# A change to a kernel

A Trainium2 kernel in Tile. Each change is traced through the code before it is run; then its result is given, and at the end why.

## The inputs

From the reference program:

~~~python
D_MODEL = 1024
BATCH = 1
SEQ = 256
DEPTH = 1
MEM_LEN = 256
D_CONV = D_MODEL
CONV_KERNEL = 31
D_SHORT = D_MODEL
SHORT_KERNEL = 3
D_POOL = D_MODEL
POOL_WINDOWS = (2, 4, 8, 16)
N_POOL_GROUPS = 4
POOL_GROUP = D_POOL // N_POOL_GROUPS
N_BRANCHES = 3
D_IN_PROJ = 2 * D_CONV + 3 * D_SHORT + D_POOL + N_BRANCHES * D_MODEL
N_XHEADS = 4
XHEAD_DIM = D_MODEL // N_XHEADS
N_EXPERTS = 32
TOP_K = 4
D_EXPERT = D_MODEL
SWIGLU_LIMIT = 7.0
SWIGLU_ALPHA = 1.702
EXPERT_BLOCK = 128
DEEPNORM_ALPHA = float((2 * DEPTH) ** 0.25)
DEEPNORM_BETA = float((8 * DEPTH) ** -0.25)
LN_EPS = 1e-5
kernel_name = "hybrid_conv_pool_xattn_moe_deepnorm"
~~~

The reference program's inputs, by name, type and shape:

~~~text
x: float32 [1, 256, 1024]
mem: float32 [1, 256, 1024]
mem_ln_g: float32 [1024]
mem_ln_b: float32 [1024]
w_in: float32 [1, 1024, 9216]
b_in: float32 [1, 9216]
conv_a_w: float32 [1, 31, 1024]
conv_a_b: float32 [1, 1024]
ln_a_g: float32 [1, 1024]
ln_a_b: float32 [1, 1024]
w_a_out: float32 [1, 1024, 1024]
b_a_out: float32 [1, 1024]
conv_b_w: float32 [1, 3, 1024]
w_b_out: float32 [1, 1024, 1024]
pool_w: float32 [1, 4, 256, 256]
pool_scale: float32 [1, 1024]
w_mix_out: float32 [1, 1024, 1024]
ln1_g: float32 [1, 1024]
ln1_b: float32 [1, 1024]
w_xq: float32 [1, 1024, 1024]
w_xk: float32 [1, 1024, 1024]
w_xv: float32 [1, 1024, 1024]
w_xo: float32 [1, 1024, 1024]
ln2_g: float32 [1, 1024]
ln2_b: float32 [1, 1024]
router_w: float32 [1, 1024, 32]
router_b: float32 [1, 32]
w_gu: float32 [1, 32, 1024, 2048]
b_gu: float32 [1, 32, 2048]
w_down: float32 [1, 32, 1024, 1024]
b_down: float32 [1, 32, 1024]
ln3_g: float32 [1, 1024]
ln3_b: float32 [1, 1024]
~~~

## The kernel

This version passes the check below. Parts that the changes do not touch are left out, as marked.

~~~python
from contextlib import ExitStack
from collections import deque
import numpy as np
import concourse.bass as bass
import concourse.tile as tile
from concourse import mybir
from concourse.bass import ds
from concourse._compat import with_exitstack
FP = mybir.dt.float32
FR = mybir.dt.float32r
BF = mybir.dt.bfloat16
I32 = mybir.dt.int32
AF = mybir.ActivationFunctionType
OP = mybir.AluOpType
AX = mybir.AxisListType.X
PSUM = bass.MemoryType.PSUM
D = 1024
T = 256
NE = 32
TAPS = 31
# ... lines 21 to 26 left out
PC = {}
_n = 0
for _name, _w in (("b_in", 72), ("conv_a", 8 * TAPS), ("conv_a_b", 8), ("ln_a_g", 8), ("ln_a_b", 8),
                  ("b_a_out", 8), ("conv_b", 24), ("pool_scale", 8), ("inv", 64), ("mem_g", 8), ("mem_b", 8),
# ... lines 31 to 37 left out
def dense_order():
# ... lines 39 to 42 left out
    for i in range(8):
        o += [("in", 24 + i), ("in", 32 + i), ("in", 16 + i)]
        if i in POOL_AFTER:
            o.append(("pool", POOL_AFTER.index(i)))
# ... lines 47 to 50 left out
    o += [("xk", i) for i in range(8)]
    o += [("a_out", i) for i in range(8)]
    o += [("mix", (kp, h)) for h in range(2) for kp in range(4)]
    o += [("xv", (kp, 1)) for kp in range(4)]
    o += [("xq", i) for i in range(8)]
    o += [("xo", (0, 0)), ("xo", (0, 1)), ("xo", (1, 0)), ("xo", (1, 1)),
          ("xo", (2, 0)), ("xo", (3, 0)), ("xo", (2, 1)), ("xo", (3, 1))]
    return o
ORDER = dense_order()
NU = len(ORDER)
NATIVE = {u for u, (k, a) in enumerate(ORDER) if k in ("xk", "xv") or (k == "in" and a in NATIVE_IN)}
RA, RE, RB = 5, 4, 12
UW = 2048
NR = RA + RE + RB
NW = NE * 12
RING_AT = tuple(range(28, 28 + 4 * 2 * RA, 4)) + tuple(range(106, 106 + 3 * 2 * RE, 3))
SLACK = 4
AHEAD = 4
# ... lines 69 to 119 stand in the diff
    LOOK = 2
    def load(u):
        raw[u] = dp.tile([128, D], FP, name="raw", tag="raw", bufs=3)
        SP.dma_start(out=raw[u], in_=wd[u])
    x_lo = slot(0, [128, 8, T], FR, "x_lo")
    aconv = slot(1, [128, 8, T], FP, "aconv")
    bu_hi = slot(2, [128, 8, T], FR, "bu_hi")
    K = slot(3, [128, 8, T], FP, "K")
    pool1 = slot(4, [128, 2, 4, T], FR, "pool1")
    x_hi = slot(5, [128, 8, T], FR, "x_hi")
    bu_lo = slot(6, [128, 8, T], FR, "bu_lo")
    pool0 = slot(7, [128, 2, 4, T], FR, "pool0")
    pooled = [pool0, pool1]
    memT = slot(8, [128, 8, T], FP, "memT")
    x_raw = ep.tile([128, 8, T], FP, name="x_raw", tag="x_raw")
    cprod = ep.tile([128, 8, T], FP, name="cprod")
    pieces = (slice(0, 2), slice(2, 5), slice(5, 8))
    SP.dma_start(out=x_raw[:, pieces[0]], in_=xT[:, pieces[0]])
    load(0)
    SP.dma_start(out=x_raw[:, pieces[1]], in_=xT[:, pieces[1]])
    SP.dma_start(out=x_raw[:, pieces[2]], in_=xT[:, pieces[2]])
    load(1)
    pt = perm.tile([128, NPAR], FP, name="par")
    SP.dma_start(out=pt[:, :NPAR1], in_=par[:, :NPAR1])
    load(2)
    memn = ep.tile([128, 2, D], FP, name="memn", tag="e1")
    def mem_load():
        SP.dma_start(out=memn, in_=mem.rearrange("(c p) d -> p c d", p=128))
    def pc(name, j, n=1):
        return pt[:, PC[name] + j:PC[name] + j + n]
    jp = dp.tile([128, 128], I32, name="jp", tag="z5")
    POOL.iota(jp, pattern=[[1, 128]], base=0, channel_multiplier=-1)
    ident = perm.tile([128, 128], FP, name="ident")
    DVE.tensor_scalar(ident, jp, 0.0, None, op0=OP.is_equal)
    ones = perm.tile([128, 128], FP, name="ones")
    DVE.memset(ones, 1.0 / D)
    dummy = perm.tile([128, 1], FP, name="dummy")
    eps = perm.tile([128, 1], FP, name="eps")
    DVE.memset(eps, EPS)
    onesb = perm.tile([128, 128], BF, name="onesb")
    DVE.memset(onesb, 1.0)
    below = perm.tile([128, 128], BF, name="below")
    DVE.tensor_scalar(below, jp, 0.0, None, op0=OP.is_gt)
    slots = perm.tile([128, CAP], FP, name="slots")
    POOL.iota(slots, pattern=[[1, CAP]], base=1, channel_multiplier=0, allow_small_or_imprecise_dtypes=True)
    def split(hi, lo, src):
        ACT.activation(hi, src, AF.Copy)
        DVE.tensor_tensor(lo, src, hi, op=OP.subtract)
    pend = []
    def split_late(hi, lo, src):
        pend.append(lambda: split(hi, lo, src))
    def run_pend():
        while pend:
            pend.pop(0)()
    def split_raw(u):
        if u in NATIVE:
            return
        whi[u] = dp.tile([128, D], FR, name="whi", tag="whi", bufs=3)
        wlo[u] = dp.tile([128, D], FR, name="wlo", tag="wlo", bufs=3)
        split(whi[u], wlo[u], raw[u])
    def tmp(name, dt=FP, w=T):
        return dp.tile([128, w], dt, name=name, tag="t1", bufs=6)
    def pd(name="pd"):
        return pp.tile([128, 512], FP, name=name, tag="pd", bufs=5)
    def ptile(name="pt"):
        return pp.tile([128, 512], FP, name=name, tag="pt", bufs=3)
    def mm_ch(u, hi, lo, rw):
        p = pd()[:, :T]
        if u in NATIVE:
            w = raw[u].rearrange("p (k c) -> p k c", k=8)
            for k in range(8):
                PE.matmul(p, w[:, k, :], rw[:, k, :], start=(k == 0), stop=(k == 7))
        else:
            h = whi[u].rearrange("p (k c) -> p k c", k=8)
            l = wlo[u].rearrange("p (k c) -> p k c", k=8)
            for k in range(8):
                PE.matmul(p, h[:, k, :], hi[:, k, :], start=(k == 0), stop=False)
                PE.matmul(p, h[:, k, :], lo[:, k, :], start=False, stop=False)
                PE.matmul(p, l[:, k, :], hi[:, k, :], start=False, stop=(k == 7))
        return p
    def mm_tok(u, acc, hi, lo, rw, kp, first, last):
        for c in range(2):
            for k in range(2):
                kk = 2 * kp + k
                s, e = first and k == 0, last and k == 1
                ts = slice(c * 128, c * 128 + 128)
                ws = slice(k * 512, k * 512 + 512)
                if u in NATIVE:
                    PE.matmul(acc[c], rw[:, kk, ts], raw[u][:, ws], start=s, stop=e)
                else:
                    PE.matmul(acc[c], hi[:, kk, ts], whi[u][:, ws], start=s, stop=False)
                    PE.matmul(acc[c], hi[:, kk, ts], wlo[u][:, ws], start=False, stop=False)
                    PE.matmul(acc[c], lo[:, kk, ts], whi[u][:, ws], start=False, stop=e)
    bg = deque()
    later = {}
    def run_bg(limit):
        while urgent and clock["dve"] < limit:
# ... lines 217 to 227 stand in the diff
        while bg:
            bg.popleft()[0]()
    def bgadd(fn, hold=0):
        bg.append((fn, hold))
    def at(key, fn):
        later.setdefault(key, []).append(fn)
    def ln_rows(pool, j, **kw):
        r = pool.tile([128, 2, D], FP, name=f"rows{j}", **kw)
        for a in range(2):
            POOL.dma_start(out=r[:, a, :], in_=rows[2 * j + a:2 * j + a + 1, :].to_broadcast([128, D]))
        return r
    def ln_tiles(n):
        st = perm.tile([128, 2, 2, 6], FP, name=f"st{n}", tag="ln_st")
        mv = perm.tile([128, 2, 2], FP, name=f"mv{n}", tag="ln_mv")
        rs = perm.tile([128, 3, 2], FP, name=f"rs{n}", tag="ln_rs")
        return st, mv, rs
    def ln_part(t, c, h, st):
        DVE.bn_stats(out=st[:, c, h, :], in_=t[:, c, h * 512:(h + 1) * 512])
    def ln_scale(c, st, mv, rs, shift):
        c0, c1 = (c, c + 1) if c is not None else (0, 2)
        for k in range(c0, c1):
            DVE.bn_aggr(out=mv[:, k, :], in_=st[:, k])
        ACT.activation(rs[:, 0, c0:c1], mv[:, c0:c1, 1], AF.Sqrt, bias=eps)
        DVE.reciprocal(rs[:, 1, c0:c1], rs[:, 0, c0:c1])
        if shift:
            DVE.scalar_tensor_tensor(rs[:, 2, c0:c1], mv[:, c0:c1, 0], -1.0, rs[:, 1, c0:c1],
                                     op0=OP.mult, op1=OP.mult)
    def ln_apply(o, t, c, mv, rs, g, b):
        DVE.scalar_tensor_tensor(t[:, c, :], t[:, c, :], mv[:, c, 0:1], g, op0=OP.subtract, op1=OP.mult)
        DVE.scalar_tensor_tensor(o[:, c, :], t[:, c, :], rs[:, 1, c:c + 1], b, op0=OP.mult, op1=OP.add)
    def ln_unit(o, t, c, mv, rs, act):
        if act:
            ACT.activation(o[:, c, :], t[:, c, :], AF.Identity, scale=rs[:, 1, c:c + 1], bias=rs[:, 2, c:c + 1])
        else:
            DVE.tensor_scalar(o[:, c, :], t[:, c, :], mv[:, c, 0:1], rs[:, 1, c:c + 1],
                              op0=OP.subtract, op1=OP.mult)
    def transposed(src, evac):
        for j in range(4):
            p = ptile("tr").rearrange("p (d t) -> p d t", d=2)
            for c in range(2):
                for d in range(2):
# ... lines 269 to 288 stand in the diff
    prods = {"n": 0}
    def conv_first(i):
        for j in (i, i + 1):
            ACT.activation(aconv[:, j, :], upad[j][:, 0:T], AF.Identity, bias=pc("conv_a_b", j),
                           scale=pc("conv_a", j * TAPS))
    def conv_prod(i, k):
        n = prods["n"]
        prods["n"] += 1
        if n == 0:
            prods["buf"] = [cprod, ep.tile([128, 8, T], FP, name="cprod", tag="x_raw")]
        n %= 8
        t = prods["buf"][n // 4][:, 2 * (n % 4):2 * (n % 4) + 2, :]
        for j in range(2):
            ACT.activation(t[:, j, :], upad[i + j][:, k:k + T], AF.Identity, scale=pc("conv_a", (i + j) * TAPS + k))
        prods[i, k] = t
    def conv_tap(i, k):
        if (i, k) in prods:
# ... lines 306 to 308 left out
        for j in (i, i + 1):
            a = aconv[:, j, :]
            DVE.scalar_tensor_tensor(a, upad[j][:, k:k + T], pc("conv_a", j * TAPS + k), a, op0=OP.mult, op1=OP.add)
    ready, active, plan = deque(), deque(), deque()
    def conv_pair(i):
        ready.append((i, deque(range(TAPS))))
    def conv_plan():
        while len(active) < 2 and ready:
            active.append(ready.popleft())
        if active:
            i, ks = active.popleft()
            k = ks.popleft()
            if k == 0:
                conv_first(i)
            elif clock["act"] < clock["pe"] + ASLACK:
                conv_prod(i, k)
            plan.append((i, k))
            if ks:
                active.append((i, ks))
    def conv_step():
        while len(plan) <= AHEAD and (active or ready):
            conv_plan()
        if not plan:
            return False
        i, k = plan.popleft()
        if k:
            conv_tap(i, k)
        if k == TAPS - 1:
            conv_sum(i)
        return True
    an_hi = an_lo = None
    csum = {}
    def conv_sum(i):
        if i == 0:
            csum["s"] = perm.tile([128, T], FP, name="csum", tag="lgT")
            DVE.tensor_tensor(csum["s"], aconv[:, 0], aconv[:, 1], op=OP.add)
        else:
            for j in range(2):
                DVE.tensor_tensor(csum["s"], csum["s"], aconv[:, i + j], op=OP.add)
    def ln_a():
        nonlocal an_hi, an_lo
        an_hi = slot(5, [128, 8, T], FR, "an_hi")
        an_lo = slot(0, [128, 8, T], FR, "an_lo")
        sq = slot(2, [128, 8, T], FP, "sq")
        box = {}
        def red(src):
            box["p"] = ptile("mean")[:, :T]
            PE.matmul(box["p"], ones, src(), start=True, stop=True)
        def center():
            for h in range(2):
                s = slice(4 * h, 4 * h + 4)
                DVE.tensor_tensor(aconv[:, s], aconv[:, s], box["p"][:, None, :].to_broadcast([128, 4, T]),
                                  op=OP.subtract)
                ACT.activation(sq[:, s], aconv[:, s], AF.Square)
        def tree():
            DVE.tensor_tensor(sq[:, 0:2], sq[:, 0:2], sq[:, 2:4], op=OP.add)
            DVE.tensor_tensor(sq[:, 4:6], sq[:, 4:6], sq[:, 6:8], op=OP.add)
            DVE.tensor_tensor(sq[:, 0:2], sq[:, 0:2], sq[:, 4:6], op=OP.add)
            DVE.tensor_tensor(sq[:, 0], sq[:, 0], sq[:, 1], op=OP.add)
        def fin():
            std = tmp("std")
            ACT.activation(std, box["p"], AF.Sqrt, bias=eps)
            DVE.reciprocal(std, std)
            box["r"] = std
        def quarter(h):
            s = slice(2 * h, 2 * h + 2)
            DVE.tensor_tensor(aconv[:, s], aconv[:, s], box["r"][:, None, :].to_broadcast([128, 2, T]), op=OP.mult)
            for i in range(2 * h, 2 * h + 2):
                ACT.activation(sq[:, i, :], aconv[:, i, :], AF.Sigmoid, bias=pc("ln_a_b", i), scale=pc("ln_a_g", i))
                DVE.tensor_scalar(aconv[:, i, :], aconv[:, i, :], pc("ln_a_g", i), pc("ln_a_b", i),
                                  op0=OP.mult, op1=OP.add)
        def finish(h):
            s = slice(2 * h, 2 * h + 2)
            DVE.tensor_tensor(aconv[:, s], aconv[:, s], sq[:, s], op=OP.mult)
            split(an_hi[:, s], an_lo[:, s], aconv[:, s])
        bgadd(lambda: red(lambda: csum["s"]))
        bgadd(center)
        bgadd(tree, 1)
        bgadd(lambda: red(lambda: sq[:, 0]))
        bgadd(fin)
        bgadd(lambda: quarter(0))
        for h in range(1, 4):
            bgadd(lambda h=h: quarter(h))
            bgadd(lambda h=h: finish(h - 1))
        bgadd(lambda: finish(3))
    PADW = 16
    wpad = [dp.tile([128, 2, PADW + T], FP, name=f"wp{i}", tag=f"z{i}") for i in (0, 1, 2, 5)]
    for t in wpad:
        POOL.memset(t[:, :, :PADW], 0.0)
    m = None
    urgent = deque()
    def flush_urgent():
        while urgent:
            urgent.popleft()()
    def pool_in(c, p):
        g, j = divmod(c, 2)
        cur = wpad[3 * (g % 2)]
        ACT.activation(cur[:, j, PADW:], p, AF.Identity, bias=pc("b_in", 40 + c))
# ... lines 407 to 410 left out
        box = {"src": cur}
        def grow(k, n):
            src, dst = box["src"], wpad[1 + n % 2]
            DVE.tensor_tensor(dst[:, :, PADW:], src[:, :, PADW:], src[:, :, PADW - k:PADW - k + T], op=OP.add)
            box["src"] = dst
        def fin():
            src = box["src"]
            pf = box["pf"] = dp.tile([128, 2, T], FP, name="pf", tag="z4")
            DVE.scalar_tensor_tensor(pf, src[:, :, PADW:], 1.0 / win, cur[:, :, PADW:], op0=OP.mult, op1=OP.subtract)
            inv = pc("inv", g * 16, win)
            DVE.tensor_tensor(pf[:, :, :win], src[:, :, PADW:PADW + win],
# ... lines 422 to 427 left out
        while k < win:
            urgent.append(lambda k=k, n=n: grow(k, n))
            k, n = 2 * k, n + 1
        urgent.append(fin)
        urgent.append(out)
    def mm_pool(u, h):
# ... lines 434 to 436 left out
        for j in range(4):
            p = pd()[:, :T]
            for k in range(2):
                s = (j // 2) * 2 + k
                PE.matmul(p, wh[:, j, k], pooled[h][:, 0, s], start=(k == 0), stop=False)
                PE.matmul(p, wh[:, j, k], pooled[h][:, 1, s], start=False, stop=False)
                PE.matmul(p, wl[:, j, k], pooled[h][:, 0, s], start=False, stop=(k == 1))
            c = 4 * h + j
            ACT.activation(m[:, c, :], p, AF.Identity, scale=pc("pool_scale", c))
    cpt = dp.tile([128, 2, 2 + T], FP, name="cp", tag="z3")
    POOL.memset(cpt[:, :, :2], 0.0)
    hold = {}
    def ev_gate_c(i, p):
        t = tmp("gc")
        ACT.activation(t, p, AF.Identity, bias=pc("b_in", 24 + i))
        hold["gc"] = t
    def ev_v(i, p):
        cv = cpt[:, i % 2, :]
        DVE.scalar_tensor_tensor(cv[:, 2:], p, pc("b_in", 32 + i), hold["gc"], op0=OP.add, op1=OP.mult)
        t = tmp("c3")
        w = lambda k: pc("conv_b", i * 3 + k)
        ACT.activation(t, cv[:, 0:T], AF.Identity, scale=w(0))
        DVE.scalar_tensor_tensor(t, cv[:, 1:1 + T], w(1), t, op0=OP.mult, op1=OP.add)
        DVE.scalar_tensor_tensor(t, cv[:, 2:2 + T], w(2), t, op0=OP.mult, op1=OP.add)
        hold["c3"] = t
    def ev_gate_b(i, p):
        t = tmp("bu")
        DVE.scalar_tensor_tensor(t, p, pc("b_in", 16 + i), hold["c3"], op0=OP.add, op1=OP.mult)
        split_late(bu_hi[:, i, :], bu_lo[:, i, :], t)
    state = {}
    def ev_q(i, p):
        h, j = divmod(i, 2)
        if j == 0:
            state["q", h] = dp.tile([128, 2, T], FP, name="q", tag=f"z{h % 2}")
        ACT.activation(state["q", h][:, j, :], p, AF.Copy, scale=1.0 / 16.0)
    def scores(h):
        q = state["q", h]
        sp = ptile("sc").rearrange("p (c m) -> p c m", c=2)
        for c in range(2):
            for kd in range(2):
                PE.matmul(sp[:, c, :], q[:, kd, c * 128:(c + 1) * 128], K[:, 2 * h + kd, :],
                          start=(kd == 0), stop=(kd == 1))
        mx = dp.tile([128, 4], FP, name="mx", tag="mx", bufs=2)
        DVE.tensor_reduce(out=mx[:, 0:2], in_=sp, axis=AX, op=OP.max, negate=True)
        pr = dp.tile([128, 2, T], FP, name="pr", tag=f"z{2 + h % 2}")
        for c in range(2):
            ACT.activation(pr[:, c, :], sp[:, c, :], AF.Exp, bias=mx[:, c:c + 1], accum_out=mx[:, 2 + c:3 + c])
        DVE.reciprocal(mx[:, 2:4], mx[:, 2:4])
# ... lines 485 to 487 left out
    def prob_t(h):
        p = ptile("prT").rearrange("p (m t) -> p m t", m=2)
        for mc in range(2):
            for c in range(2):
                PE.transpose(p[:, mc, c * 128:(c + 1) * 128], state["pr", h][:, c, mc * 128:(mc + 1) * 128], ident)
        t = dp.tile([128, 2, T], FP, name="prTs", tag=f"z{4 + h % 2}")
        ACT.activation(t, p, AF.Copy)
        state["prT", h] = t
    def pv(h):
        t = state["prT", h]
        p = ptile("pv").rearrange("p (d t) -> p d t", d=2)
        for d in range(2):
            c0 = h * 256 + d * 128
            for mc in range(2):
                PE.matmul(p[:, d, :], state["V"][:, mc, c0:c0 + 128], t[:, mc, :], start=(mc == 0), stop=(mc == 1))
# ... lines 503 to 506 left out
    def router_fold():
# ... lines 508 to 510 left out
        DVE.tensor_tensor(wb, rw, pc("ln2_b", 0, 8)[:, :, None].to_broadcast(sh3), op=OP.mult)
        DVE.tensor_tensor(rw, rw, pc("ln2_g", 0, 8)[:, :, None].to_broadcast(sh3), op=OP.mult)
        for a, src in enumerate((rw, wb)):
            DVE.tensor_reduce(out=sw[:, a, :], in_=src.rearrange("p k e -> p e k"), axis=AX, op=OP.add)
        state["sw"] = sw
    def router_sums():
        p = ptile("sw")[:, :2 * NE].rearrange("p (a e) -> p a e", a=2)
        PE.matmul(p, ones, state["sw"], start=True, stop=True)
        DVE.tensor_scalar(swg[:, 0, :], p[:, 0, :], float(D), None, op0=OP.mult)
        DVE.scalar_tensor_tensor(swg[:, 1, :], p[:, 1, :], float(D), pc("router_b", 0, NE), op0=OP.mult, op1=OP.add)
    def router_half(h):
        x1 = state["x1"]
        if h == 0:
            state["lp"] = ptile("lgT")
        rT = {}
        for j in (2 * h, 2 * h + 1):
            p = pd("tr").rearrange("p (d t) -> p d t", d=2)
            for d in range(2):
                for c in range(2):
                    k = 2 * j + d
                    PE.transpose(p[:, d, c * 128:(c + 1) * 128], x1[:, c, k * 128:(k + 1) * 128], ident)
            rT[j] = dp.tile([128, 2, T], FP, name="rT", tag=f"z{j}")
# ... lines 533 to 536 left out
        for k in range(4 * h, 4 * h + 4):
            PE.matmul(state["lp"][:NE, :T], rw[:, k, :], rT[k // 2][:, k % 2], start=(k == 0), stop=(k == 7))
    def residual(base, acc, h, c):
        s = slice(h * 512, (h + 1) * 512)
        DVE.scalar_tensor_tensor(base[:, c, s], base[:, c, s], ALPHA, acc[c], op0=OP.mult, op1=OP.add)
# ... lines 542 to 547 left out
    def ring_load(n, pool, tag, parts=1):
        ring[n] = pool.tile([128, UW], FP, name="ring", tag=tag)
        w = UW // parts
        return [lambda i=i: SP.dma_start(out=ring[n][:, i * w:(i + 1) * w], in_=wm[n, :, i * w:(i + 1) * w])
                for i in range(parts)]
    def sigm(p, arg, o):
        ACT.activation(o, p, AF.Sigmoid, bias=pc("b_in", arg))
        return o
    def evac(u, kind, arg, p):
        if kind == "in":
            if arg < 8:
                state["pa"] = p
            elif arg < 16:
                i = arg - 8
                sg = sigm(p, arg, tmp("sg"))
                DVE.scalar_tensor_tensor(upad[i][:, TAPS - 1:], state["pa"], pc("b_in", i), sg,
# ... lines 564 to 568 left out
            elif arg < 24:
                ev_gate_b(arg - 16, p)
            elif arg < 32:
                ev_gate_c(arg - 24, p)
            elif arg < 40:
                ev_v(arg - 32, p)
            elif arg < 48:
                pool_in(arg - 40, p)
            elif arg < 56:
                sigm(p, arg, state["sa"][:, arg - 48, :])
            elif arg < 64:
# ... lines 580 to 583 left out
                i = arg - 64
                sg = sigm(p, arg, tmp("sc"))
                DVE.tensor_tensor(m[:, i, :], m[:, i, :], sg, op=OP.mult)
                DVE.tensor_tensor(m[:, i, :], m[:, i, :], state["t"], op=OP.add)
        elif kind == "xk":
            ACT.activation(K[:, arg, :], p, AF.Copy)
        elif kind == "b_out":
            state["yb"] = p
        elif kind == "a_out":
            t = tmp("ya")
            DVE.scalar_tensor_tensor(t, p, pc("b_a_out", arg), state["sa"][:, arg, :], op0=OP.add, op1=OP.mult)
            DVE.tensor_tensor(m[:, arg, :], m[:, arg, :], t, op=OP.add)
            split_late(state["m_hi"][:, arg, :], state["m_lo"][:, arg, :], m[:, arg, :])
        elif kind == "xq":
            ev_q(arg, p)
    operand = {"in": lambda: (x_hi, x_lo, x_raw), "xk": lambda: (None, None, memT),
               "b_out": lambda: (bu_hi, bu_lo, None), "a_out": lambda: (an_hi, an_lo, None),
# ... lines 601 to 607 stand in the diff
            split_raw(u + LOOK)
        run_pend()
        if kind in operand:
# ... lines 611 to 618 stand in the diff
        else:
            kp, h = arg
            if kp == 0:
                state["acc", h] = [pd("acc") for _ in range(2)]
            acc = state["acc", h]
            if kind == "xv":
                if arg == (0, 0):
                    state["V"] = slot(4, [128, 2, D], FP, "V")
                mm_tok(u, acc, None, None, memT, kp, kp == 0, kp == 3)
                if kp == 3:
                    for c in range(2):
                        ACT.activation(state["V"][:, c, h * 512:(h + 1) * 512], acc[c], AF.Copy)
            else:
                hi, lo = (state["m_hi"], state["m_lo"]) if kind == "mix" else (state["o_hi"], state["o_lo"])
                mm_tok(u, acc, hi, lo, None, kp, kp == 0, kp == 3)
                if kp == 3:
                    if h == 0:
                        state["ln"] = ln_tiles(1 if kind == "mix" else 2)
                    for c in range(2):
                        residual(state["x1"], acc, h, c)
# ... lines 639 to 653 stand in the diff
        at(("post", u + 3), lambda h=h: prob_t(h))
        at(("post", u + 4), lambda h=h: pv(h))
    def ln1_tail():
        x1, (st, mv, rs), r = state["x1"], state["ln"], state["rows1"]
        ln_scale(None, st, mv, rs, False)
        for c in range(2):
            ln_apply(x1, x1, c, mv, rs, r[:, 0, :], r[:, 1, :])
    def ln1_transpose():
        hi = slot(1, [128, 8, T], FR, "x1_hi")
        lo = slot(2, [128, 8, T], FR, "x1_lo")
        state["x1_hi"], state["x1_lo"] = hi, lo
        transposed(state["x1"], lambda j, p: split(hi[:, 2 * j:2 * j + 2, :], lo[:, 2 * j:2 * j + 2, :], p))
    at(("post", first["mix", (3, 1)]), ln1_tail)
    at(("post", first["mix", (1, 0)]), router_fold)
    at(("post", first["mix", (3, 0)]), router_sums)
    at(("post", first["xo", (2, 1)]), lambda: router_half(0))
    def rows2_scale():
        ACT.activation(state["rows2"], state["rows2"], AF.Copy, scale=ALPHA)
    at(("post", first["xq", 6]), rows2_scale)
    def preload(func):
        ACT.activation(dummy, eps, func)
    at(("post", first["xo", (3, 0)]), lambda: preload(AF.Sqrt))
    at(("post", first["xq", 0] - 1), ln1_transpose)
    for i, s in enumerate(pieces):
        split(x_hi[:, s], x_lo[:, s], x_raw[:, s])
# ... lines 679 to 681 left out
    for u in range(NU):
# ... lines 683 to 688 left out
        if u == 12:
            SP.dma_start(out=pt[:, NPAR1:], in_=par[:, NPAR1:])
        if (kind, arg) == ("pool", 0):
            m = ep.tile([128, 8, T], FP, name="m", tag="e1")
        if (kind, arg) == ("in", 48):
            state["sa"] = slot(7, [128, 8, T], FP, "sa")
        if (kind, arg) == ("a_out", 0):
            flush_bg()
            state["m_hi"] = slot(2, [128, 8, T], FR, "m_hi")
            state["m_lo"] = slot(6, [128, 8, T], FR, "m_lo")
        if (kind, arg) == ("mix", (0, 0)):
            early.close()
            pools["re"] = ctx.enter_context(tc.tile_pool(name="ringE", bufs=1, side="right", reuse_waits="tile"))
            state["x1"] = slot(7, [128, 2, D], FP, "x1")
            POOL.dma_start(out=state["x1"], in_=xn.rearrange("(c p) d -> p c d", p=128))
            state["rows1"] = ln_rows(bp, 0, tag="b0")
        if (kind, arg) == ("xq", 0):
            state["rows2"] = ln_rows(bp, 1, tag="b8")
# ... lines 707 to 712 stand in the diff
        DVE.bn_aggr(out=mv[:, c, :], in_=st[:, c])
    lgT = perm.tile([NE, T], FP, name="lgT", tag="lgT")
    ACT.activation(rs[:, 0, :], mv[:, :, 1], AF.Sqrt, bias=eps)
    ACT.activation(lgT, state["lp"][:NE, :T], AF.Copy)
    r2 = state["rows2"]
    dense.close()
    pools["rb"] = ctx.enter_context(tc.tile_pool(name="ringB", bufs=1, reuse_waits="tile"))
    mw = ctx.enter_context(tc.tile_pool(name="moew", bufs=1, reuse_waits="tile"))
    mq = ctx.enter_context(tc.tile_pool(name="mpsum", bufs=1, space=PSUM, reuse_waits="tile"))
    def fetch(n, now=True):
        if n < NW and n not in ring:
            todo = ring_load(n, *ring_place(n), 2 if n == NW - 1 else 1)
            if not now:
                return todo
            for f in todo:
                f()
        return []
# ... lines 730 to 734 left out
    DVE.reciprocal(rs[:, 1, :], rs[:, 0, :])
    DVE.scalar_tensor_tensor(rs[:, 2, :], mv[:, :, 0], -1.0, rs[:, 1, :], op0=OP.mult, op1=OP.mult)
    lbase = spare[:, 1]
    for c in range(2):
        DVE.scalar_tensor_tensor(lbase[:, c, :], swg[:, 0, :], rs[:, 2, c:c + 1], swg[:, 1, :], op0=OP.mult, op1=OP.add)
    for c in range(2):
        ln_unit(yn, x1, c, mv, rs, True)
    def misc(name="mi"):
        return mq.tile([128, 512], FP, name=name, tag="mi")
    acc = [[mq.tile([128, 512], FP, name=f"acc{c}{h}") for h in range(2)] for c in range(2)]
    lq = misc("lg")
    for c in range(2):
        PE.transpose(lq[:, c * NE:(c + 1) * NE], lgT[:, c * 128:(c + 1) * 128], ident[:NE, :NE])
    sh = [128, 2, NE]
    def rt(name, dt=FP, shape=None):
        return mw.tile(shape or sh, dt, name=name)
# ... lines 751 to 756 left out
    for t in eqp:
        POOL.memset(t[:, :, :PADE], 0.0)
    for c in range(2):
        DVE.scalar_tensor_tensor(lg[:, c, :], lq[:, c * NE:(c + 1) * NE], rs[:, 1, c:c + 1], lbase[:, c, :],
                                 op0=OP.mult, op1=OP.add)
    m8 = rt("m8", shape=[128, 2, 8])
    for c in range(2):
        DVE.max(out=m8[:, c, :], in_=lg[:, c, :])
    v4 = m8[:, :, 3:4].to_broadcast(sh)
    eq = eqp[0][:, :, PADE:]
    DVE.tensor_tensor(eq, lg, v4, op=OP.is_equal)
    DVE.tensor_tensor(gt, lg, v4, op=OP.is_gt)
    ngm = rt("ngm", shape=[128, 2])
    left = rt("left", shape=[128, 2])
# ... lines 771 to 774 left out
    src, k, n = eqp[0], 1, 0
    while k < NE:
        dst = eqp[1 + n % 2]
        DVE.tensor_tensor(dst[:, :, PADE:], src[:, :, PADE:], src[:, :, PADE - k:PADE - k + NE], op=OP.add)
        between[n]()
        src, k, n = dst, 2 * k, n + 1
    ex = rt("ex")
    for c in range(2):
        ACT.activation(ex[:, c, :], lg[:, c, :], AF.Exp, bias=ngm[:, c:c + 1])
    preload(AF.Sigmoid)
    DVE.tensor_tensor(sel, src[:, :, PADE:], left[:, :, None].to_broadcast(sh), op=OP.is_le)
    DVE.tensor_tensor(sel, sel, eq, op=OP.mult)
    selb = rt("selb", BF)
    DVE.tensor_tensor(selb, sel, gt, op=OP.add)
    pq = misc("pos")
    PE.matmul(pq[:, 0:NE], below, selb[:, 0, :], start=True, stop=True)
    PE.matmul(pq[:, NE:2 * NE], onesb, selb[:, 0, :], start=True, stop=False)
    PE.matmul(pq[:, NE:2 * NE], below, selb[:, 1, :], start=False, stop=True)
    PE.matmul(pq[:, 2 * NE:3 * NE], onesb, selb[:, 0, :], start=True, stop=False)
    PE.matmul(pq[:, 2 * NE:3 * NE], onesb, selb[:, 1, :], start=False, stop=True)
# ... lines 795 to 800 left out
    def finish_routing():
        DVE.tensor_copy(out=cmx, in_=pq[0:1, 2 * NE:3 * NE])
        DVE.tensor_tensor(ex, ex, selb, op=OP.mult)
        DVE.tensor_reduce(out=left, in_=ex, axis=AX, op=OP.add)
        DVE.reciprocal(left, left)
        DVE.tensor_tensor(gates, ex, left[:, :, None].to_broadcast(sh), op=OP.mult)
        DVE.tensor_copy(out=cnt[:, :NE], in_=cmx)
        DVE.tensor_reduce(out=cmx[:, 0:1], in_=cmx, axis=AX, op=OP.max)
        DVE.tensor_copy(out=cnt[:, NE:], in_=cmx[:, 0:1])
    def hpt():
        return mq.tile([128, 512], FP, name="hp", tag="hp", bufs=2)
    def ypt():
        return mq.tile([128, 512], FP, name="yp", tag="yp")
    def onehot(g):
# ... lines 815 to 818 left out
        xg = mw.tile([128, 8, 2 * CAP], FP, name="xg", tag="xg", bufs=2)
        return xg, G
    def gather(xg, G, p, k0, n):
        p = p.rearrange("p (d t) -> p d t", d=4)
        for k in range(k0, k0 + n):
            for c in range(2):
                PE.matmul(p[:, k % 4, :], yn[:, c, k * 128:(k + 1) * 128], G[:, c].rearrange("p a b -> p (a b)"),
                          start=(c == 0), stop=(c == 1))
        for k in range(k0, k0 + n):
            if k % 2 == 0:
                ACT.activation(xg[:, k, :], p[:, k % 4, :], AF.Identity, scale=pc("ln2_g", k), bias=pc("ln2_b", k))
            else:
                DVE.tensor_scalar(xg[:, k, :], p[:, k % 4, :], pc("ln2_g", k), pc("ln2_b", k),
                                  op0=OP.mult, op1=OP.add)
    def spread(g, G):
# ... lines 834 to 837 left out
        for c in range(2):
            PE.transpose(p[:, c, :], Gg[:, c].rearrange("p a b -> p (a b)"), ident)
# ... lines 840 to 842 left out
    def up_part(hp, xs, w, ks):
        wv = w.rearrange("p (k h c) -> p k h c", h=2, c=512)
        for i, kk in enumerate(ks):
            for h in range(2):
                PE.matmul(hp[64 * h:64 * h + 64, :], xs(kk), wv[:, i, h, :], start=(kk == 0), stop=(kk == 7))
    def act_half(hs, bias, act, b):
        hT = misc("hT").rearrange("p (q h t) -> p q h t", q=4, h=2)
        for q in range(4):
            PE.transpose(hT[:, q].rearrange("p a b -> p (a b)"), hs[:, q * 128:(q + 1) * 128], ident)
        hb = mw.tile([128, 4, 2, CAP], FP, name="hb", tag="hb")
        DVE.tensor_tensor(hb, hT, bias.rearrange("p (q h) -> p q h", h=2)[:, :, :, None]
# ... lines 854 to 856 left out
        ACT.activation(sg, hb[:, :, 0, :], AF.Sigmoid, scale=SWISH)
# ... lines 858 to 860 left out
    def down(yp, act, w, fs):
        wv = w.rearrange("p (k h c) -> p k h c", h=2, c=512)
        for i, f in enumerate(fs):
            for h in range(2):
                PE.matmul(yp[64 * h:64 * h + 64, :], act[:, f, :], wv[:, i, h, :], start=(f == 0), stop=(f == 7))
# ... lines 866 to 871 left out
        DVE.tensor_copy(out=ys[po:po + 64, 512:1024], in_=yp[64:128, :])
    def new_ys(name="ys"):
        return mw.tile([128, D], FP, name=name, tag="ys")
    def scatter(GTp, ys, rows_):
        for c in range(2):
            for h in range(2):
                PE.matmul(acc[c][h], GTp[:rows_, c, :], ys[:rows_, h * 512:(h + 1) * 512], start=False, stop=False)
# ... lines 879 to 881 left out
    POOL.dma_start(out=bd, in_=bdn)
    yf = mw.tile([128, D], FP, name="yf", tag="xg", bufs=2)
    yf = [[yf[:, :512], yf[:, 512:]], [mw.tile([128, 512], FP, name="yf", tag=t) for t in ("hb", "hs")]]
    for c, eng in enumerate((POOL, DVE)):
        for h in range(2):
            s = slice(h * 512, (h + 1) * 512)
            eng.tensor_tensor(yf[c][h], yn[:, c, s], r2[:, 0, s], op=OP.mult)
            eng.tensor_tensor(yf[c][h], yf[c][h], r2[:, 1, s], op=OP.add)
    def acc_residual(c):
        for h in range(2):
            PE.matmul(acc[c][h], ident, yf[c][h], start=True, stop=False)
    def acc_bias():
        gp = misc("gT")
        for c in range(2):
            PE.transpose(gp[:NE, c * 128:(c + 1) * 128], gates[:, c, :], ident)
        gT = perm.tile([NE, T], FP, name="gT", tag="lgT")
        ACT.activation(gT, gp[:NE, :T], AF.Copy)
        for c in range(2):
            for h in range(2):
                PE.matmul(acc[c][h], gT[:, c * 128:(c + 1) * 128], bd[:, h * 512:(h + 1) * 512],
                          start=False, stop=False)
    def overflow():
        kw = dict(min_val=0, max_val=T, skip_runtime_bounds_check_because="a count of tokens")
        top = nc.values_load(cnt[0:1, NE:NE + 1], **kw)
        wv = wm.rearrange("(e u) p c -> e u p c", u=12)
        bg = pt[:, PC["b_gu"]:PC["b_gu"] + 512].rearrange("p (e n) -> p e n", e=NE)
# ... lines 908 to 917 left out
        DVE.tensor_copy(out=col[:, 2:4], in_=gates[:, :, ds(e, 1)].rearrange("p c e -> p (c e)"))
        DVE.tensor_copy(out=col[:, 4:20], in_=bg[:, ds(e, 1), :].rearrange("p e n -> p (e n)"))
# ... lines 920 to 1034 left out
    st, mv, rs = ln_tiles(3)
# ... lines 1036 to 1063 left out
def pack(i):
    f = {k: np.asarray(v) for k, v in i.items()}
    x, mem = f["x"][0], f["mem"][0]
    src = {"in": col_units(f["w_in"][0]), "xk": col_units(f["w_xk"][0]), "xq": col_units(f["w_xq"][0]),
# ... lines 1068 to 1073 left out
        pu.append(np.stack(t, axis=1).reshape(128, 1024))
    src["pool"] = pu
    wd = np.stack([src[k][a] for k, a in ORDER])
    xT = np.ascontiguousarray(x.T.reshape(8, 128, T).transpose(1, 0, 2))
# ... lines 1078 to 1080 left out
    wm = np.concatenate([gu, dn], axis=1).reshape(NE * 12, 128, UW)
# ... lines 1082 to 1088 left out
    par = np.concatenate([
# ... lines 1090 to 1096 left out
    rows = np.stack([f["ln1_g"][0], f["ln1_b"][0], f["ln2_g"][0], f["ln2_b"][0],
# ... lines 1098 to 1100 left out
def kernel(**inputs):
# ... lines 1102 to 1104 left out
    arrays, args = {}, []
    for name, a in pack(inputs):
        a = np.ascontiguousarray(a)
        arrays[f"in_{name}"] = a
        args.append(nc.dram_tensor(f"in_{name}", a.shape, mybir.dt.from_np(a.dtype), kind="ExternalInput").ap())
    args.append(nc.dram_tensor("out_0", (T, D), FP, kind="ExternalOutput").ap())
# ... lines 1111 to 1114 left out
~~~

## The check

Each version is built for the chip and then run in the instruction-level simulator with its race detector on. The run must end, and the outputs must be finite and agree with the reference within bounds. A version can fail by a data race, a semaphore race, a deadlock, NaN or inf, wrong values, a read of memory that it has not written, or a refusal by the build. The simulator fills memory that was never written with NaN and refuses most reads of bytes that still belong to an earlier tile. Tile gives a tile its slot at its first write; tiles of one tag take their slots in the order in which the code first writes them, while other ready work may be reordered; a deadlock over slots is found when the kernel is built.

## Change 1, to the kernel above

~~~diff
--- before.py
+++ after.py
@@ -69,51 +69,130 @@
 ASLACK = 0
 EARLY_BG = True
 MEM_AT = 8
-class Paced:
-    def __init__(self, engine, clock, key):
-        self._e, self._c, self._k = engine, clock, key
-    def __getattr__(self, name):
-        f = getattr(self._e, name)
-        def call(*args, **kw):
-            o = kw.get("out", args[0] if args else None)
-            n = 1
-            for x in o.shape[1:]:
-                n *= x
-            if self._k == "pe":
-                rate = n / 2400.0
-                if name == "transpose":
-                    t = rate * 2
-                else:
-                    t = rate if args[1].dtype == FR else 4 * rate
-            elif self._k == "act":
-                t = 0.2 + n / 1400.0
-            else:
-                src = kw.get("in_", args[1] if len(args) > 1 else None)
-                if name in ("bn_stats", "tensor_reduce"):
-                    n = 1
-                    for x in src.shape[1:]:
-                        n *= x
-                fast = name in ("tensor_scalar", "tensor_copy")
-                t = 0.13 + n * (0.00052 if fast else 0.00104)
-            self._c[self._k] += t
-            return f(*args, **kw)
-        return call
+class Plan:
+    HOP = 0.14
+    LOAD = 1.9
+    def __init__(self):
+        self.t = dict.fromkeys(("pe", "dve", "act", "pool", "dma"), 0.0)
+        self.t["dma"] = 1.7
+        self.t["pe"] = 1.0
+        self.home, self.turn, self.seen = {}, {}, {}
+        self.log = []
+        self.on = True
+    def pool(self, pool):
+        plan = self
+        class Pool:
+            def tile(self, shape, dt, *, name, tag=None, **kw):
+                t = pool.tile(shape, dt, name=name, **({} if tag is None else {"tag": tag}), **kw)
+                if tag is not None:
+                    n = plan.turn.get((id(pool), tag), 0)
+                    plan.turn[id(pool), tag] = n + 1
+                    plan.home[t.name] = (id(pool), tag, n % kw.get("bufs", 1))
+                return t
+        return Pool()
+    def engine(self, engine, key):
+        plan = self
+        class Engine:
+            def __getattr__(self, name):
+                f = getattr(engine, name)
+                def call(*args, **kw):
+                    plan.note(key, name, args, kw)
+                    return f(*args, **kw)
+                return call
+        return Engine()
+    def span(self, ap):
+        lo = hi = ap.offset
+        for step, n in ap.ap[1:]:
+            hi += step * (n - 1)
+        return self.home.get(ap.name, ap.name), lo, hi + 1
+    @staticmethod
+    def size(ap):
+        n = 1
+        for x in ap.shape[1:]:
+            n *= x
+        return n
+    def cost(self, key, name, out, ins):
+        n = self.size(out)
+        src = ins[0] if ins else out
+        if key == "dma":
+            return n * out.shape[0] * 4 / 360e3
+        if key == "pe":
+            if name == "transpose":
+                return 2 * max(n, 64) / 2400
+            if ins[1].dtype == FP:
+                return max(4 * n, 2 * n + 512) / 2400 + 0.002
+            return max(n, 128) / 2400 + 0.002
+        if key == "act":
+            ptr = sum(self.size(x) == 1 for x in ins[1:]) > 0
+            return (0.10 if str(src.space) == "SB" else 0.05) + 0.09 * ptr + n / 1200
+        if key == "pool":
+            return 0.1 + n / 450
+        if name in ("bn_stats", "tensor_reduce"):
+            n = self.size(src)
+        if name == "reciprocal":
+            return 0.07 + n / 160
+        fast = name in ("tensor_scalar", "tensor_copy", "memset") and str(src.space) == "SB"
+        return (0.13 if name in ("scalar_tensor_tensor", "tensor_scalar") else 0.07) + n / (1920 if fast else 960)
+    def note(self, key, name, args, kw):
+        if not self.on:
+            return
+        aps = [x for x in (*args, *kw.values()) if hasattr(x, "offset") and hasattr(x, "ap")]
+        out = kw.get("out", args[0] if args else aps[0])
+        ins = [x for x in aps if x is not out]
+        outs = [out]
+        acc = kw.get("accum_out")
+        if acc is not None:
+            outs.append(acc)
+            ins = [x for x in ins if x is not acc]
+        start = self.t[key]
+        for group, hazard in ((ins, (True,)), (outs, (True, False))):
+            for x in group:
+                if str(x.space) not in ("SB", bass.MemoryType.PSUM):
+                    continue
+                h, lo, hi = self.span(x)
+                for a, b, wrote, end, eng in self.seen.get(h, ()):
+                    if a < hi and lo < b and wrote in hazard:
+                        if eng != key:
+                            end += self.HOP
+                        elif key == "dve" and wrote:
+                            end += 0.13
+                        else:
+                            continue
+                        start = max(start, end)
+        far = name == "dma_start"
+        end = start + (1.0 if far and key == "pool" else self.cost(key, name, out, ins))
+        self.t[key] = end
+        self.log.append((key, name, start, end))
+        if far:
+            end += self.LOAD + (key == "pool") * self.size(out) * 512 / 360e3
+        for group, wrote in ((ins, False), (outs, True)):
+            for x in group:
+                if str(x.space) not in ("SB", bass.MemoryType.PSUM):
+                    continue
+                h, lo, hi = self.span(x)
+                old = self.seen.get(h, [])
+                self.seen[h] = [r for r in old if not (lo <= r[0] and r[1] <= hi and (wrote or (not r[2] and r[4] == key)))]
+                self.seen[h].append((lo, hi, wrote, end, key))
 @with_exitstack
-def trunk(ctx, tc, xT, xn, mem, wd, wm, bdn, par, rows, out, upto=None):
+def trunk(ctx, tc, xT, xn, mem, wd, wm, bdn, par, rows, out, debug=None):
     nc = tc.nc
-    clock = {"pe": 6.0, "dve": 4.0, "act": 4.0, "step": 0, "hold": 0}
-    POOL, SP = nc.gpsimd, nc.sync
-    PE, DVE, ACT = (Paced(e, clock, k) for e, k in ((nc.tensor, "pe"), (nc.vector, "dve"), (nc.scalar, "act")))
+    plan_ = Plan()
+    clock = plan_.t
+    pace = {"step": 0, "hold": 0}
+    PE, DVE, ACT, POOL, SP = (plan_.engine(e, k) for e, k in (
+        (nc.tensor, "pe"), (nc.vector, "dve"), (nc.scalar, "act"), (nc.gpsimd, "pool"), (nc.sync, "dma")))
+    if debug is not None:
+        debug.append(plan_)
     ctx.enter_context(tc.manual_schedule())
-    perm = ctx.enter_context(tc.tile_pool(name="perm", bufs=1))
+    perm = plan_.pool(ctx.enter_context(tc.tile_pool(name="perm", bufs=1)))
     ringA = ctx.enter_context(tc.tile_pool(name="ringA", bufs=1))
     dense = ExitStack()
     early = ExitStack()
-    ep = early.enter_context(tc.tile_pool(name="early", bufs=1, side="right"))
-    bp = dense.enter_context(tc.tile_pool(name="big", bufs=1))
+    ep = plan_.pool(early.enter_context(tc.tile_pool(name="early", bufs=1, side="right")))
+    bp = plan_.pool(dense.enter_context(tc.tile_pool(name="big", bufs=1)))
     big = {k: None for k in range(9)}
-    dp = dense.enter_context(tc.tile_pool(name="dense", bufs=1))
-    pp = dense.enter_context(tc.tile_pool(name="dpsum", bufs=1, space=PSUM))
+    dp = plan_.pool(dense.enter_context(tc.tile_pool(name="dense", bufs=1)))
+    pp = plan_.pool(dense.enter_context(tc.tile_pool(name="dpsum", bufs=1, space=PSUM)))
     def slot(k, shape, dt, name):
         return bp.tile(shape, dt, name=name, tag=f"b{k}")
     raw, whi, wlo = {}, {}, {}
@@ -217,11 +296,11 @@
             urgent.popleft()()
         while clock["dve"] < limit and conv_step():
             pass
-        while bg and clock["dve"] < limit and clock["step"] >= clock["hold"]:
+        while bg and clock["dve"] < limit and pace["step"] >= pace["hold"]:
             fn, hold = bg.popleft()
             fn()
             if hold:
-                clock["hold"] = clock["step"] + hold
+                pace["hold"] = pace["step"] + hold
     def flush_bg():
         while conv_step():
             pass
@@ -269,20 +348,38 @@
                     k = 2 * j + d
                     PE.transpose(p[:, d, c * 128:(c + 1) * 128], src[:, c, k * 128:(k + 1) * 128], ident)
             evac(j, p)
-    def mem_norm():
-        st, mv, rs = ln_tiles(0)
-        for c in range(2):
+    def mem_norm(u):
+        st, mv, rs = mem_ln = [perm.tile([128] + list(x.shape[1:]), FP, name=f"mem{i}")
+                               for i, x in enumerate(ln_tiles(0))]
+        def stats(c):
             for h in range(2):
                 ln_part(memn, c, h, st)
-        ln_scale(None, st, mv, rs, True)
+            DVE.bn_aggr(out=mv[:, c, :], in_=st[:, c])
+        def root():
+            ACT.activation(rs[:, 0, :], mv[:, :, 1], AF.Sqrt, bias=eps)
+        def scale():
+            DVE.reciprocal(rs[:, 1, :], rs[:, 0, :])
+            DVE.scalar_tensor_tensor(rs[:, 2, :], mv[:, :, 0], -1.0, rs[:, 1, :], op0=OP.mult, op1=OP.mult)
+        def turn(j):
+            p = ptile("tr").rearrange("p (d t) -> p d t", d=2)
+            for c in range(2):
+                for d in range(2):
+                    k = 2 * j + d
+                    PE.transpose(p[:, d, c * 128:(c + 1) * 128], memn[:, c, k * 128:(k + 1) * 128], ident)
+            def ev():
+                for d in range(2):
+                    k = 2 * j + d
+                    ACT.activation(memT[:, k, :], p[:, d, :], AF.Identity, scale=pc("mem_g", k), bias=pc("mem_b", k))
+            at(("post", u + 12 + j), ev)
+        at(("post", u), mem_load)
+        at(("post", u + 4), lambda: stats(0))
+        at(("post", u + 5), lambda: stats(1))
+        at(("post", u + 7), root)
+        at(("post", u + 8), scale)
         for c in range(2):
-            ln_unit(memn, memn, c, mv, rs, True)
-    def mem_transpose():
-        def ev(j, p):
-            for d in range(2):
-                k = 2 * j + d
-                ACT.activation(memT[:, k, :], p[:, d, :], AF.Identity, scale=pc("mem_g", k), bias=pc("mem_b", k))
-        transposed(memn, ev)
+            at(("post", u + 9 + c), lambda c=c: ln_unit(memn, memn, c, mv, rs, True))
+        for j in range(4):
+            at(("post", u + 11 + j), lambda j=j: turn(j))
     upad = [ep.tile([128, TAPS - 1 + T], FP, name=f"u{i}") for i in range(8)]
     for i in range(8):
         POOL.memset(upad[i][:, :TAPS - 1], 0.0)
@@ -601,7 +698,7 @@
                "xq": lambda: (state["x1_hi"], state["x1_lo"], None)}
     def step(u):
         kind, arg = ORDER[u]
-        clock["step"] = u
+        pace["step"] = u
         if u + LOOK + 1 < NU:
             load(u + LOOK + 1)
         if u + LOOK < NU:
@@ -611,8 +708,6 @@
             p = mm_ch(u, *operand[kind]())
             if EARLY_BG:
                 run_bg(clock["pe"] + SLACK)
-            clock["dve"] = max(clock["dve"], clock["pe"])
-            clock["act"] = max(clock["act"], clock["pe"])
             evac(u, kind, arg, p)
         elif kind == "pool":
             mm_pool(u, arg)
@@ -639,15 +734,11 @@
                     if kind == "mix" or h == 0:
                         for c in range(2):
                             ln_part(state["x1"], c, h, state["ln"][0])
-        clock["dve"] = max(clock["dve"], clock["pe"] - 3.0)
-        clock["act"] = max(clock["act"], clock["pe"] - 3.0)
         for f in later.pop(("post", u), []):
             f()
         run_bg(clock["pe"] + SLACK)
     first = {ka: u for u, ka in enumerate(ORDER)}
-    at(("post", MEM_AT), mem_load)
-    at(("post", MEM_AT + 4), mem_norm)
-    at(("post", MEM_AT + 7), mem_transpose)
+    mem_norm(MEM_AT)
     for h in range(4):
         u = first["xq", 2 * h + 1]
         at(("post", u + 1), lambda h=h: scores(h))
@@ -707,6 +798,7 @@
             state["o_hi"] = slot(5, [128, 8, T], FR, "o_hi")
             state["o_lo"] = slot(6, [128, 8, T], FR, "o_lo")
         step(u)
+    plan_.on = False
     x1, (st, mv, rs) = state["x1"], state["ln"]
     router_half(1)
     for c in range(2):
~~~

### Trace

1. The hunks in order.
 - `Paced` is replaced by `Plan`, a Python-side time model with wrappers for pools and engines. It emits no instruction. The parameter `upto` becomes `debug`.
 - `clock` becomes `plan_.t`. POOL and SP are now wrapped, and so are pools `perm`, `ep`, `bp`, `dp`, `pp`.
 - `run_bg` takes `step` and `hold` from `pace`.
 - `mem_norm(u)` replaces `mem_norm` and `mem_transpose`. New perm tiles `mem0`, `mem1`, `mem2`; work is spread over posts 8 to 23.
 - `step` sets `pace["step"]`, and four `max` lines on the clocks go.
 - The `at` calls become `mem_norm(MEM_AT)`.
 - `plan_.on = False` comes after the dense loop.

2. Pool wrapper. `pool.tile(shape, dt, name=name, ...)` passes the tag only when given. Could untagged tiles all take the wrapper's variable `t` as tag? The passing code has `upad = [ep.tile(..., name=f"u{i}") for i in range(8)]`, eight live untagged tiles in a bufs=1 pool with no variable of their own. The tag there must come from `name`, and the wrapper forwards `name`. `bufs` travels in `kw`. Printed calls on wrapped pools all give `name`. The question closes at that line.

3. Engine wrapper. `note` runs first, then `return f(*args, **kw)`, so instructions and results are unchanged. Operands by call form:
 - `POOL.iota(jp, pattern=...)`: out is args[0], `ins` is empty, `src = ins[0] if ins else out`. Legal.
 - `DVE.bn_stats(out=..., in_=...)`: `args` is empty, so the eager default is `aps[0]`, which exists.
 - `PE.matmul(p, w, rw)`: `ins[1]` is the moving operand. A transpose returns before `ins[1]` is read.
 - `activation` with `accum_out`: it is moved from `ins` to `outs`.
 - DMA: the DRAM side is skipped by the `space` test.
 `span` needs `offset`, `ap` and `name` on each on-chip operand. That tiles carry them like views is not printed; `t.name` and `x.space` rest on the same builder object. This is an unproved point, with nothing printed against it.

4. Names. `clock["step"]` and `clock["hold"]` vanish from `plan_.t`; the printed users are both moved to `pace`. The printed readers `clock["dve"]`, `clock["act"]` and `clock["pe"]` exist as keys. `plan_` does not collide with the deque `plan`. `upto` has no printed reader. In `note`, the loop changes its local `end` but reassigns it at `end = start + ...`. The `seen` tuples have five fields on both sides.

5. The statistics tiles. `enumerate(ln_tiles(0))` makes three tagged tiles that nobody writes and copies their shapes: [128,2,2,6], [128,2,2], [128,3,2]. Does an unwritten `ln_st` tile block `ln_tiles(1)`? A slot is given at the first write, and these have none, so they hold no slot. Growth is 96 + 16 + 24 = 136 bytes per partition before padding. The total cannot be formed, and the growth is small.

6. The memory norm by hand, with u = 8.
 - post 8: `mem_load` writes `memn`.
 - post 12, 13: `stats(0)`, `stats(1)` write `st[:, c]` and `mv[:, c, :]`.
 - post 15: `root` writes `rs[:, 0, :]` with bias `eps`.
 - post 16: `scale` writes `rs[:, 1, :]` and `rs[:, 2, :]`.
 - post 17, 18: `ln_unit` on ACT, reading rs rows 1 and 2.
 - post 19 to 22: `turn(0..3)`.
 - post 20 to 23: `ev` for each.
 Each read follows its write in code, and shapes equal those of `ln_scale(None, ...)`. The Trainium skill's VectorE page says a same-engine read-after-write needs a semaphore; these are tracked tile accesses, so the waits are generated.

7. Is `ev` lost when registered during a post? `turn(0)` runs from `later.pop(("post", 19))` and calls `at(("post", 20), ev)`, a key not yet popped. Post 20 then runs `turn(1)` and after it `ev(0)`. The last, `ev(3)`, lands at 23. Nothing is lost, and `p` is bound per call.

8. PSUM. `ptile` has three slots. `turn(3)` at post 22 reuses the slot of `turn(0)`, evacuated at post 20. At most two transposes wait at once. Each p is [128,512] fp32, 2 KiB, one bank; four disjoint transposes fill it and nothing accumulates. It closes.

9. Tag `e1`. `memn` and `m` share it, and `m` is created at `("pool", 0)`. The last read of `memn` moves from post 15 to post 22. Would `m` be written first? That would leave ACT waiting for PE transposes placed later. `pool 0` comes inside the loop over 24+i, 32+i, 16+i. Lines 39 to 42 are left out, but inputs 40 to 43 must precede it, and `conv_pair` depends on inputs 0 to 15. If 0 to 15 and 40 to 47 stand there, 24 units precede the loop and pool 0 is at 27 or later, above 22. The ring positions and the 130-unit total (72 in, 2 pool, seven kinds of 8) fit, but the hidden lines keep this from being certain.

10. `memT` is complete at post 23. Its readers are `xk` and `xv`. The printed loop alone adds 24 `in` and two `pool` units before lines 47 to 50, so no printed reader precedes post 23. `mem_g` and `mem_b` come from `pt`, whose second part loads at u = 12, before 20.

11. Pacing now differs, so background work is issued elsewhere. Under manual schedule this changes code order and may expose slot cycles.
 - `conv_prod` puts products n = 4..7 in a tile with tag `x_raw`. A native `in` unit reading `x_raw` afterwards could be a cycle. `NATIVE_IN` is left out. The old gate also let ACT products start once the first pair was ready, which makes early native units likely.
 - At most five entries are planned against eight product buffers, whatever the clock. Closed by `while len(plan) <= AHEAD`.
 - `an_hi`, `an_lo`, `sq` reuse slots 5, 0, 2. `bg` runs only when `conv_step()` returned False, and not before `ln_a` is called; that call is left out. `flush_bg()` at `a_out 0` precedes `m_hi`.
 - `std` holds one of six `t1` slots from `fin` to `quarter(3)`. If five other temporaries are live beside it and a sixth comes, a cycle can follow. The `xk` units just before `a_out` take none.

12. Urgent work. `pool_in` for group 2 rewrites `wpad[0]`, which group 0's queued `grow` and `fin` read. Could a slower `run_bg` leave them queued? Group 0 is queued after c = 1 and overwritten at c = 4. A split unit costs PE 24 × 0.109 = 2.6 us, so three give 7.8 us. DVE exceeds pe + 4 by about one step, near 1 us, and urgent items go before convolution; group 0 needs about 2 us. A lag of DVE only helps. Whether lines 407 to 410 also flush is not printed. It closes by estimate only.

13. Weighing. No printed line fails. Emitted instructions are of the same kinds and mostly only moved; the memory norm has new statistics tiles, and the clock decides which taps become ACT products. The riskiest new access is the later read of `memn` at post 22 against the first write of `m`, closed by the position of `("pool", 0)` after the input units. The remaining doubt is a slot deadlock in hidden ordering under the new pacing, then a missing attribute in `span`. The forecast is a pass.

Verdict before the run: it passes the check (chance of passing: 80 in 100).

### Result

The version deadlocked.

~~~text
DeadlockException: Deadlock detected!
Tile x1_3775 (needed by I-3776, InstDMACopy from kernel.py::100) is waiting for a slot of tag 'b7' of pool 'big' (bufs=1); all of that tag's slots are held by sa_3108.
Tile an_hi_757 (needed by I-3173, InstActivation from kernel.py::100) is waiting for a slot of tag 'b5' of pool 'big' (bufs=1); all of that tag's slots are held by x_hi_80.
Tile raw_3256 (needed by I-3257, InstDMACopy from kernel.py::100) is waiting for a slot of tag 'raw' (without tag= or offset=, a tile's tag is its name) of pool 'dense' (bufs=3); all of that tag's slots are held by raw_3141, raw_3176, raw_3221.
If the tiles on a line above must be live at the same time, raise bufs= for their tag or give some of them another tag.
  line 1203, in kernel: with tile.TileContext(nc) as tc:
~~~

## Trying a fix

`an_hi` takes tag 'b5' at its first write, the activation I-3173 in `finish(0)`, while `x_hi` still holds that slot. I-3173 lies between `raw_3141` and `raw_3176`, soon after `sa_3108`, made at `("in", 48)`. Later non-native `in` units, likely 50 to 55, still read `x_hi`. The `split_raw` of those more than two steps on stands behind I-3173 on ACT, so PE cannot finish with `x_hi`; the unsplit `raw` tiles then stop the loads. `x1` behind `sa` is a consequence. `Plan` and the removed `max` lines let `run_bg` drain the convolution and reach `finish` this early; step 11 checked only `conv_step()`. The order of a first write into a shared `bufs=1` tag and the old tile's last read is safer not resting on a clock. Slots 0 and 2 (`an_lo` over `x_lo`, `sq` over `bu_hi`) carry the same slip, so one starting hold covers all three.

~~~diff
--- before.py
+++ after.py
@@ -179,5 +179,5 @@
     plan_ = Plan()
     clock = plan_.t
-    pace = {"step": 0, "hold": 0}
+    pace = {"step": 0, "hold": max(u for u, (k, _) in enumerate(ORDER) if k in ("in", "b_out"))}
     PE, DVE, ACT, POOL, SP = (plan_.engine(e, k) for e, k in (
         (nc.tensor, "pe"), (nc.vector, "dve"), (nc.scalar, "act"), (nc.gpsimd, "pool"), (nc.sync, "dma")))
~~~

The first `bg` entry now waits for the last `in` or `b_out` unit. `run_bg` follows that unit's `mm_ch`, whose splits were emitted two steps earlier, so every reader of slots 0, 2 and 5 precedes the new writes. `flush_bg` still finishes before `a_out`. `std` now meets no row of `in` temporaries. Convolution and urgent work keep the new pacing. The remaining risk is a later fault that the deadlock hid; a pass is expected. Chance of passing: 86 in 100.

The patched version passed the check.

The run confirms that holding the background queue ends this deadlock; the patched version was not run on a chip. Units 50 to 55 were a guess at left-out order, marked likely, and the shares of `Plan` and the removed `max` lines were not tested apart. The patch cures the fault, slightly broadly: `red` also waits. By the printed code a hold before `center` should suffice; it was not run. The try put slot 2 beside slot 5, but the message names no wait for 'b2', and `center` writes `sq` on ACT before I-3173, so slot 2 was covered only as a precaution.

## Why change 1 failed

The deciding rule is given by the check: a tile takes its slot at its first write, and with `bufs=1` that write waits for the last use of the tile before it. Nothing in `run_bg` tied the queue to the end of the `in` units. In the first passing kernel, the printed lines keep that order only by the old pacing; the call of `ln_a` is left out.

On a chip. The build stops while the instructions are being ordered, so no program exists and nothing reaches a chip.

The trace in hindsight. Step 11 went wrong. It listed "`an_hi`, `an_lo`, `sq` reuse slots 5, 0, 2" and stopped at "`bg` runs only when `conv_step()` returned False". That shows the convolution is caught up, not that `x_hi` has had its last read. `flush_bg()` at `a_out 0` is only the latest moment for the queue, not the earliest.

Its line on `std` looked only at the `xk` units, as if the queue ran there and not among the `in` units. The removed `max` lines were listed in step 1 but never followed to the test `clock["dve"] < limit` in `run_bg`.

Step 13 took "only moved" as harmless, though it ranked a slot deadlock first among the doubts. Its "No printed line fails" was false: the blocked write of `an_hi` in `finish` is printed. The access it called riskiest, the read of `memn` against the first write of `m`, does not appear in the message.

To carry over. When a change alters the clock that decides where queued work is emitted, find for each queued first write into a shared `bufs=1` tag the last reader of the old tile. Where that reader depends, directly or through other engines, on work that stands behind the write on its in-order engine, the build deadlocks: a gate in the code, safer than an estimated time, can place the write after the reader, or the tile can take another tag or the tag more `bufs=`. Elsewhere the write only waits.
